# A change to a kernel

A Trainium2 kernel in raw Bass. Each change is traced through the code before it is run; then its result is given, and at the end why.

## The inputs

From the reference program:

~~~python
D_MODEL = 1024
BATCH = 1
SEQ = 256
DEPTH = 2
N_HEADS = 16
HEAD_DIM = D_MODEL // N_HEADS
N_MIXERS = 2
GRID_W = 64
NA_ROWS = 8
NA_COLS = 16
DIL_GROUPS = ((128, 1), (512, 4), (2048, 16))
N_GROUPS = len(DIL_GROUPS)
BAND_BLOCK = 128
D_FF = -(-8 * D_MODEL // (3 * 256)) * 256
RMS_EPS = 1e-6
NEG_INF = -1e30
N_A_LAYERS = (DEPTH + 1) // 2
N_B_LAYERS = DEPTH // 2
D_MIX = D_MODEL
GROUP_W = D_MIX // 4
HEAD_DIM_2 = 64
GLA_HEADS = GROUP_W // HEAD_DIM_2
GLA_GATE_RANK = 16
GLA_GATE_NORMALIZER = 16.0
GLA_CHUNK = 64
FOX_HEADS = GROUP_W // HEAD_DIM_2
FOX_BLOCK = 128
SSM_HEADS = GROUP_W // HEAD_DIM_2
SSM_HEAD_DIM = HEAD_DIM_2
SSM_GROUPS = 2
SSM_STATE = 128
SSM_CONV = 4
SSM_CHUNK = 128
SSM_XBC = GROUP_W + 2 * SSM_GROUPS * SSM_STATE
SC_GROUPS = 4
SC_CONV = 3
D_FF_2 = 2816
EPS = 1e-6
GLA_COLS = 4 * GROUP_W + GLA_GATE_RANK
FOX_COLS = 3 * GROUP_W + FOX_HEADS
SSM_COLS = GROUP_W + SSM_XBC + SSM_HEADS
SC_COLS = 3 * GROUP_W
_drawn_inputs = setup_inputs
def setup_inputs(seed=0):
    out = dict(first_inputs(seed))
    for name, value in second_inputs(seed + 1).items():
        if name != "x":
            out[name + "_2"] = value
    return out
def setup_inputs(seed=0):
    import zlib
    import numpy as np
    out = dict(_drawn_inputs(seed))
    spreads = {}
    factors = {'norm_ffn_post': 2.782,
     'ffn1_norm_2': 8.0,
     'mix_norm_2': 3.292,
     'gla_b_gate_2': 6.726,
     'gla_norm_2': 28.487,
     'fox_b_forget_2': 14.021,
     'fox_q_norm_2': 8.0,
     'fox_k_norm_2': 8.0,
     'fox_out_norm_2': 53.327,
     'ssm_conv_b_2': 19.191,
     'ssm_D_2': 26.72,
     'ssm_norm_2': 54.885,
     'sc_out_norm_2': 57.078,
     'ffn2_norm_2': 8.0}
    for name, (base, spread) in spreads.items():
        noise = np.random.default_rng([zlib.crc32(name.encode()), seed]).standard_normal(out[name].shape)
        drawn = base * np.exp(spread * noise) if base else spread * noise
        out[name] = jnp.asarray(drawn.astype(out[name].dtype))
    for name, factor in factors.items():
        out[name] = (out[name] * factor).astype(out[name].dtype)
    return out
~~~

## The kernel

This version passes the check below. Parts that the changes do not touch are left out, as marked.

~~~python
from contextlib import ExitStack
import numpy as np
from concourse import mybir
F32 = mybir.dt.float32
FR = mybir.dt.float32r
U32 = mybir.dt.uint32
ALU = mybir.AluOpType
ACT = mybir.ActivationFunctionType
AX = mybir.AxisListType
D = 1024
S = 256
FF = 2816
NF = FF // 128
NK = 8
NH = 16
RAW = 3
RING = 4
PW = 2048
# ... lines 19 to 26 left out
def plan():
    out = []
    def wide(name, layer, rows=8, col=0, cols=1024):
        step = PW // cols
# ... lines 31 to 96 left out
        self.at = {}
        self.known = False
    def up(self, *names):
        self.n += self.by
        for name in names:
            self.at[name if isinstance(name, tuple) else (name,)] = self.n
        return self.sem, self.by
    def of(self, *name):
        return self.sem, self.at[name] if self.known else 1
class Line:
    def __init__(self, on):
        self.on = on
        self.passed = {}
    def wait_ge(self, sem, n):
        if self.passed.get(sem.name, 0) < n:
            self.passed[sem.name] = n
            self.on.wait_ge(sem, n)
# ... lines 114 to 121 left out
BASE = [0, 16, 49, 89, 122, 155, 174, 207, 240, 259, 292]
TOK_FIRST = (1, 3, 4)
# ... lines 124 to 126 left out
def build(nc, w_all, x_in, w_gu, cst, dist, prm, post, rpb, out):
    ctx = ExitStack()
    with ctx:
# ... lines 130 to 137 left out
        rr_ = sb("rr", [128, 2])
# ... lines 139 to 141 left out
        rb = sb("rb", [128, S])
# ... lines 143 to 145 left out
        raw = [sb(f"raw{i}", [128, PW]) for i in range(RAW)]
        wh = [sb(f"wh{i}", [128, PW], FR) for i in range(RING)]
        wl = [sb(f"wl{i}", [128, PW], FR) for i in range(RING)]
# ... lines 149 to 158 left out
        AN = arena(att_of("n") + [("nV", [128, 2, D], F32), ("nq", [128, 4, 512], F32),
# ... lines 160 to 162 left out
        AD = arena([("doh", [128, NK, S], FR), ("dol", [128, NK, S], FR)] + att_of("d") +
# ... lines 164 to 191 left out
        NL, NFR = H["hSS"][:, 0, :].rearrange("p (t n) -> p t n", t=2), H["hSS"][:, 1, :]
        P = [ctx.enter_context(nc.psum_tensor(f"P{i}", [128, 512], F32)) for i in range(8)]
# ... lines 194 to 200 left out
        mm, tx, ta, th = (signal(n) for n in ("pe_proj", "pe_turn", "pe_att", "pe_mix"))
        hi, ax, aa, af, ah = (signal(n) for n in ("act_wh", "act_x", "act_att", "act_ffn", "act_mix"))
        lo, vx, va, vf, vh = (signal(n) for n in ("dve_wl", "dve_x", "dve_att", "dve_ffn", "dve_mix"))
# ... lines 204 to 209 left out
        def grp(ap, n):
            return ap.rearrange("p (a b) -> p a b", a=n)
# ... lines 212 to 219 left out
        TRI = cst_("tri", 512).rearrange("p (a b) -> p a b", a=2)
# ... lines 221 to 231 left out
        def halfs(hf):
            return slice(hf * 512, hf * 512 + 512)
        def toks(t):
            return slice(t * 128, t * 128 + 128)
        def far(ap):
            return ap.rearrange("p (j t) -> p t j", t=2)
        def near(ap):
            return ap.rearrange("p (t j) -> p t j", t=2)
        def tile(ap, t):
# ... lines 241 to 246 stand in the diff
            return (((7, 3), (5, 6), (0, 1), (2, 4)) if s in TOK_FIRST else ((0, 3), (1, 4), (7, 6), (2, 5)))[j % 4]
        SQJ = {0: AN["ntm"], 1: AN["nV"], 2: AF["fsj"], 3: AD["dsj"], 5: AF["fsj"], 6: H["hxn"], 8: AF["fsj"],
               9: H["hxn"]}
# ... lines 250 to 253 left out
        NPA, NTA = ([AN[n + str(h)] for h in range(2)] for n in ("npA", "ntA"))
        DPA, DTA = ([AD[n + str(h)] for h in range(2)] for n in ("dpA", "dtA"))
        def sp_program(e):
            q = Line(e)
            def fetch(m):
                if m >= RAW:
                    q.wait_ge(*hi.of(m - RAW))
                    q.wait_ge(*lo.of(m - RAW))
                w = width(m)
                q.on.dma_start(raw[m % RAW][:, 0:w], w_all[m, :, 0:w]).then_inc(*s_raw[m % RAW].up(m))
            def gain_row(s, gb):
                if s:
                    q.wait_ge(*mm.of("half", s - 1, 1, 1))
                    q.wait_ge(*vx.of("lo", s, 1, 7))
                    q.wait_ge(*ax.of("sq", s, 1, 1))
                q.on.dma_start(gb, post[POST[s]:POST[s] + 1, :].broadcast_to([128, D])).then_inc(*s_post.up(s))
# ... lines 270 to 305 left out
        def pe_program(e):
            t_ = Line(e)
            held = {}
            def claim(b):
                for sig, *name in held.pop(b, ()):
                    t_.wait_ge(*sig.of(*name))
            def mul(o, l, r, start, stop):
                return t_.on.matmul(o, l, r, start=start, stop=stop, skip_group_check=True)
# ... lines 314 to 328 left out
            def feat(s, m, b, c0=0, c1=8, between=None):
                n = 2 if PL[m][0] == "P" else 1
                h4 = wh[m % RING][:, 0:n * 1024].rearrange("p (j c n) -> p j c n", j=n, c=NK)
                l4 = wl[m % RING][:, 0:n * 1024].rearrange("p (j c n) -> p j c n", j=n, c=NK)
                if c0 == 0:
                    claim(b)
                t_.wait_ge(*hi.of(m))
                for j in range(n):
                    o = P[b][:, j * S:(j + 1) * S]
                    for c in range(c0, c1):
                        for t in range(2):
                            t_.wait_ge(*ax.of("hi", s, t, c))
                        mul(o, h4[:, j, c, :], xh[:, c, :], c == 0 and j == 0, False)
                        for t in range(2):
                            t_.wait_ge(*vx.of("lo", s, t, c))
                        mul(o, h4[:, j, c, :], xl[:, c, :], False, False)
                    t_.wait_ge(*lo.of(m))
                    for c in range(c0, c1):
                        k = mul(o, l4[:, j, c, :], xh[:, c, :], False, c == NK - 1)
                    if c1 == 8 and j == n - 1:
                        k.then_inc(*mm.up(("piece", m)))
                    if j == 0 and between is not None:
                        between()
            def beside(s, m, banks, c0=0, c1=8, low_first=False):
                h4 = wh[m % RING][:, :].rearrange("p (j c n) -> p j c n", j=2, c=NK)
                l4 = wl[m % RING][:, :].rearrange("p (j c n) -> p j c n", j=2, c=NK)
                def high(j, start, end):
# ... lines 356 to 358 left out
                    t_.wait_ge(*hi.of(m))
                    for c in range(c0, c1):
                        for t in range(2):
                            t_.wait_ge(*ax.of("hi", s, t, c))
                            t_.wait_ge(*vx.of("lo", s, t, c))
                        k = mul(P[b][:, :], h4[:, j, c, :], flat(xx[:, c, :, :]), start and c == 0, end and c == NK - 1)
                    return k
                def low(j, start, end):
# ... lines 367 to 369 left out
                    t_.wait_ge(*lo.of(m))
# ... lines 371 to 375 left out
                    one_(j, c0 == 0, False)
                for j in range(2):
# ... lines 378 to 396 stand in the diff
                w3 = wh[m % RING][:, 0:512].rearrange("p (c n) -> p c n", c=NK)
                claim(b)
                t_.wait_ge(*hi.of(m))
                t_.wait_ge(*lo.of(m))
                for c in range(NK):
                    k = mul(P[b][0:64, :], w3[:, c, :], flat(xx[:, c, :, :]), c == 0, c == NK - 1)
                k.then_inc(*mm.up(("piece", m)))
# ... lines 404 to 412 left out
            def block(s, m, i, c, t, banks, names=(), perm=False):
                step = 4 // len(banks)
                h3 = wh[m % RING][:, :].rearrange("p (c n) -> p c n", c=step)
                l3 = wl[m % RING][:, :].rearrange("p (c n) -> p c n", c=step)
                if m:
                    t_.wait_ge(*hi.of(m))
                for z in ((0, 1) if perm else (t,)):
                    t_.wait_ge(*ax.of("hi", s, z, c))
# ... lines 421 to 435 left out
            def tok(s, m, k0, banks, between=None, perm=False):
                step = 4 // len(banks[0])
# ... lines 438 to 456 left out
            def gates_first(s):
# ... lines 458 to 460 left out
                def part(p, t):
                    g, c0 = place[p]
                    for i in range(4):
                        names = [("tok", s, g, t)] if p % 2 and i == 3 else []
                        if t and i == 3:
                            names.append(("piece", m + p))
                        block(s, m + p, i, c0 + i, t, (banks[g][t],), names)
                        if t == 0:
                            border(s, 4 * p + i)
# ... lines 470 to 549 left out
            def scores_na(p):
                t_.wait_ge(*va.of("q", 0, p))
                for h in range(2):
                    claim(2 + h)
                for t in range(2):
                    for h in range(2):
                        q = AN["nq"][64 * h:64 * h + 64, p % 4, :]
                        k = mul(P[2 + h][:, t * S:(t + 1) * S], q[:, toks(t)], q[:, S:2 * S], True, True)
                k.then_inc(*ta.up(("s", 0, p)))
                for h in range(2):
                    held[2 + h] = [(va, "r", 0, p, h)]
            def probs(s, n, pA, banks, place):
                for h in range(2):
                    b = banks[h]
                    claim(b)
                    t_.wait_ge(*va.of("n", s, n, h))
                    for c in range(4):
                        k = t_.on.transpose(P[b][:, toks(place[c])], pA[h][:, toks(c)], ident)
# ... lines 568 to 574 stand in the diff
                    for h in range(2):
                        t_.wait_ge(*aa.of("c", 0, p, h))
                        k = mul(P[b][64 * h:64 * h + 64, 0:S], AN["nV"][:, y, (2 * p + h) * 64:(2 * p + h) * 64 + 64],
                                NTA[h][:, y * S:(y + 1) * S], y == 0, y == 1)
                k.then_inc(*ta.up(("o", 0, p)))
# ... lines 580 to 587 left out
            def opnd_att(s):
                oh, ol = (AN["noh"], AN["nol"]) if s == 0 else (AD["doh"], AD["dol"])
# ... lines 590 to 593 left out
            def values_start(banks):
                def high(m, i, t):
                    c = 2 * m + i
                    t_.wait_ge(*ax.of("hi", 0, t, c))
# ... lines 598 to 628 left out
            def na():
# ... lines 630 to 637 left out
                for i in range(4):
                    held[2 + i] = [(aa, "V", 0, i)]
                factors(0)
                for f in range(8):
                    def between():
                        if f >= 2:
                            probs_na(f - 2)
                        if f >= 1:
# ... lines 646 to 653 stand in the diff
                        scores_na(7)
                        values_na(5)
                    if i == 5:
# ... lines 657 to 663 left out
            def scores_dil(n):
                f, t = n // 2, n % 2
                t_.wait_ge(*va.of("q", 2, f, 2))
                for h in range(2):
                    claim(2 + h)
                for z in range(3):
                    for h in range(2):
                        q = AD["dq"][64 * h:64 * h + 64, (f % 2) * 3 + z, :]
                        if z == 0:
                            k = mul(P[2 + h][:, 0:256], q[:, toks(t)], q[:, S:2 * S], True, True)
                        else:
                            k = mul(P[2 + h][:, toks(z + 1)], q[:, toks(t)], q[:, S + t * 128:S + t * 128 + 128], True, True)
                k.then_inc(*ta.up(("s", 2, n)))
                for h in range(2):
                    held[2 + h] = [(va, "r", 2, n, h)]
            def probs_dil(n):
# ... lines 680 to 686 stand in the diff
                t_.wait_ge(*aa.of("V", 2, 2, 3))
                for y, v in enumerate((V_[:, 0, 0, :], V_[:, 0, 1, :], V_[:, 1, t, :], V_[:, 2, t, :])):
                    for h in range(2):
                        t_.wait_ge(*aa.of("c", 2, n, h))
                        k = mul(P[b][64 * h:64 * h + 64, toks(t)], v[:, (2 * f + h) * 64:(2 * f + h) * 64 + 64],
                                DTA[h][:, toks(y)], y == 0, y == 3)
                k.then_inc(*ta.up(("o", 2, n)))
                held[b] = [(vx, "ol", 2, f)]
            def dil():
                t_.wait_ge(*s_cst.of(0))
                b0 = BASE[2]
# ... lines 698 to 702 left out
                for z in (1, 2):
                    banks = ((6, 7), (3, 5)) if z == 1 else ((2, 4), (3, 5))
                    for m in range(4):
                        tok(2, b0 + 4 * z + m, 2 * m, banks, None, True)
                        if z == 1 and m == 0:
                            claim(0)
                            t_.wait_ge(*vx.of("rb", 2))
# ... lines 710 to 713 left out
                    for i in range(4):
                        held[banks[i // 2][i % 2]] = [(aa, "V", 2, z, i)]
                for f in range(8):
                    for z in range(3):
                        def between():
                            if f and z == 0:
                                if f >= 2:
                                    probs_dil(2 * f - 3)
# ... lines 722 to 729 stand in the diff
                            if f >= 2:
                                values_dil(2 * f - 3)
                def after(i, t):
                    if i == 0:
                        probs_dil(13)
                        scores_dil(14)
# ... lines 736 to 748 left out
            def hybrid(s):
# ... lines 750 to 753 left out
                ce, g3, g4, g5, vg, SS = H["hce"], H["hg3"], H["hg4"], H["hg5"], H["hvg"], H["hSS"]
# ... lines 755 to 773 left out
                def sums():
                    claim(7)
                    t_.wait_ge(*gh.of("a", s, 1))
                    for i in range(2):
                        mul(P[7][:, 4 * i:4 * i + 4], TRI[:, 0, 0:128], av[:, i, :], True, True)
# ... lines 779 to 790 stand in the diff
                        claim(b)
                        for h in range(4):
                            k = mul(P[b][:, toks(h)], av[:, t, h:h + 1].broadcast_to([128, 128]), TRI[:, 0, 0:128], True,
# ... lines 794 to 881 left out
                def gla_turn():
# ... lines 883 to 899 left out
                    k.then_inc(*th.up(("at", s)))
                    held[3] = [(vh, "at", s, 0)]
                    held[5] = [(vh, "at", s, 1)]
                def gla_state():
# ... lines 904 to 910 stand in the diff
                            col = (c // 2) * 256 + f * 128
                            k = mul(P[b][:, col:col + 128], H["hg1"][pb:pb + 64, t * 256 + f * 128:t * 256 + f * 128 + 128],
                                    vg[pb:pb + 64, t, toks(f)], True, True)
# ... lines 914 to 916 left out
                def gla_out():
                    claim(6)
                    t_.wait_ge(*vh.of("at", s, 1))
# ... lines 920 to 934 left out
                def flush(c):
                    b = YBANK[c]
                    claim(b)
                    t_.wait_ge(*vh.of("y", s, c))
                    for t in range(2):
                        for j in range(2):
                            k = t_.on.transpose(P[b][:, j * S + t * 128:j * S + t * 128 + 128],
                                                H["hy"][:, t, (c + j) * 128:(c + j + 1) * 128], ident)
                    k.then_inc(*th.up(("y", s, c)))
                    held[b] = [(vh, "yl", s, c)]
# ... lines 945 to 959 left out
                tok(s, m + 7, 4, ((6,), (0,)), iter_(middle))
                held[6] = [(ah, "vz", s, 0)]
# ... lines 962 to 971 stand in the diff
                    gla_turn()
                    values(1)
                tok(s, m + 10, 0, ((6,), (0,)), iter_(third))
# ... lines 975 to 984 stand in the diff
                    if i == 5:
                        claim(7)
# ... lines 987 to 1010 left out
        def act_program(e):
            a = Line(e)
            step = {"at": 0}
# ... lines 1014 to 1028 left out
            def ahead(m):
                while step["at"] <= min(m + 1, len(PL) - 1):
                    high(step["at"])
                    step["at"] += 1
# ... lines 1033 to 1166 left out
            def turned_probs(s, i, tA, bank, w):
# ... lines 1168 to 1170 left out
                a.on.activation(tA[:, 0:w], P[bank][:, 0:w], ACT.Copy).then_inc(*ah.up(("c", s, i)))
            def exps(s, n, pA, sm, rows, scale):
                for h in range(2):
                    a.wait_ge(*va.of("m", s, n, h))
                    if n >= 2:
                        a.wait_ge(*va.of("n", s, n - 2, h))
# ... lines 1177 to 1180 left out
                    k.then_inc(*aa.up(("e", s, n, h)))
            def both_probs(s, n, tA, banks):
                for h in range(2):
                    a.wait_ge(*ta.of("t", s, n, h))
                    if n:
                        a.wait_ge(*ta.of("o", s, n - 1))
# ... lines 1187 to 1196 stand in the diff
                exps(0, p, NPA, AN["nsmA"], ((0, 256), (256, 256)), 1.0)
            def probs_dil(n):
                both_probs(2, n, DTA, (4, 5) if n < 15 else (2, 3))
            def exps_dil(n):
                exps(2, n, DPA, AD["dsmA"], ((0, 512),), 0.125)
# ... lines 1202 to 1207 left out
            def na():
# ... lines 1209 to 1218 left out
                a.wait_ge(*gx.of("r", 0))
                a.wait_ge(*mm.of("piece", 3))
                for i in range(4):
# ... lines 1222 to 1234 stand in the diff
                        exps_na(7)
                        out_na(5)
                    if i == 5:
# ... lines 1238 to 1242 left out
            def dil():
                b0 = BASE[2]
# ... lines 1245 to 1247 left out
                for z in range(3):
# ... lines 1249 to 1255 left out
                    a.wait_ge(*mm.of("piece", b0 + 4 * z + 3))
                    banks = ((0, 1, 2, 4), (6, 7, 3, 5), (2, 4, 3, 5))[z]
                    for i in ((2, 3, 0, 1) if z == 1 else range(4)):
                        a.on.activation(AD["dV"][:, z, i // 2, halfs(i % 2)], P[banks[i]][:, :], ACT.Identity, bias=0.0,
# ... lines 1260 to 1275 stand in the diff
                        exps_dil(14)
                    if i == 3:
                        probs_dil(14)
                        exps_dil(15)
                        out_dil(6)
# ... lines 1281 to 1284 left out
                drain(2, b0 + 36, attend)
            def hybrid(s):
# ... lines 1287 to 1290 left out
                nacs, eac, den = hc3[:, 0:8], hc3[:, 8:16], hc3[:, 16:20]
                hvz, hvg, xb, cv, ce = H["hvz"], H["hvg"], H["hxb"], H["hcv"], H["hce"]
# ... lines 1293 to 1298 left out
                def flush(c):
                    names = {0: "gla_norm_2", 2: "fox_out_norm_2", 4: "ssm_norm_2"}
                    b = YBANK[c]
                    a.wait_ge(*th.of("y", s, c))
                    if c == 0:
                        a.wait_ge(*th.of("og", s))
                    for j in range(2):
                        n = a.on.activation(YOP[c][0][:, j * S:(j + 1) * S], P[b][:, j * S:(j + 1) * S], ACT.Identity,
                                            bias=0.0, scale=par(names[c], l, j))
                    n.then_inc(*ah.up(("yh", s, c)))
                def side(dst, m, banks, z):
# ... lines 1310 to 1345 left out
                a.wait_ge(*mm.of("piece", m + 5))
                a.wait_ge(*gx.of("r", s))
                for t in range(2):
                    a.on.activation(H["hqk"][:, t, :], P[4 + t][:, :], ACT.Identity, bias=0.0,
                                    scale=rr_[:, t:t + 1]).then_inc(*ah.up(("qk", s, t)))
                for t, sq in enumerate((H["hfq"], H["hfk"])):
                    a.wait_ge(*ah.of("qk", s, t))
# ... lines 1353 to 1355 left out
                a.on.activation(Xs[:, :], P[1][:, :], ACT.Copy).then_inc(*ah.up(("xs", s)))
                a.wait_ge(*th.of("bt", s))
                a.on.activation(Bt_[:, :], P[2][:, 0:256], ACT.Copy).then_inc(*ah.up(("bt", s)))
                root(sm[:, 80:96], nw[:, 2, 0:16], ah, gh.of("v", s, "qk"), "root", s, "qk")
                a.wait_ge(*vh.of("nacs", s))
                a.on.activation(eac, nacs, ACT.Exp, bias=0.0, scale=-1.0).then_inc(*ah.up(("eac", s)))
# ... lines 1362 to 1368 stand in the diff
                a.wait_ge(*th.of("gu", s))
                for f in range(2):
                    n = a.on.activation(g1[:, f * S:(f + 1) * S], P[1][:, f * S:(f + 1) * S], ACT.Identity,
                                        bias=par("gla_b_gate_2", l, f), scale=1.0)
# ... lines 1373 to 1378 left out
                a.on.activation(ST[:, :], P[4][:, 0:256], ACT.Copy).then_inc(*ah.up(("st", s)))
                a.wait_ge(*ah.of("g2a", s))
                a.on.activation(g2[:, :], g2[:, :], ACT.Exp, bias=0.0, scale=-1.0).then_inc(*ah.up(("g2e", s)))
                a.wait_ge(*ah.of("g2e", s))
                a.on.activation(g2[:, :], g2[:, :], ACT.Ln, bias=one, scale=1.0).then_inc(*ah.up(("g2l", s)))
                a.wait_ge(*mm.of("piece", m + 7))
                for t, b in enumerate((6, 0)):
                    a.on.activation(hvz[:, t, :], P[b][:, :], ACT.Identity, bias=0.0,
                                    scale=rr_[:, t:t + 1]).then_inc(*ah.up(("vz", s, t)))
# ... lines 1388 to 1390 left out
                a.on.activation(g3[:, :], g2[:, :], ACT.Exp, bias=0.0, scale=1.0 / 16).then_inc(*ah.up(("e3", s)))
                a.on.activation(g4[:, :], g2[:, :], ACT.Exp, bias=0.0, scale=-1.0 / 16).then_inc(*ah.up(("e4", s)))
# ... lines 1393 to 1395 left out
                a.on.activation(g5[:, :], g5[:, :], ACT.Exp, bias=0.0, scale=1.0 / 16).then_inc(*ah.up(("e5", s)))
# ... lines 1397 to 1405 left out
                a.on.activation(g1[:, :], P[1][:, :], ACT.Copy).then_inc(*ah.up(("ket", s)))
# ... lines 1407 to 1409 left out
                ahead(m + 13)
                root(sm[:, 104:112], nw[:, 3, 0:8], ah, gh.of("v", s, "o"), "root", s, "o")
# ... lines 1412 to 1418 stand in the diff
                a.wait_ge(*ah.of("vz", s, 1))
                a.on.activation(hvz[:, :, 256:512], hvz[:, :, 256:512], ACT.Silu).then_inc(*ah.up(("z", s, 1)))
# ... lines 1421 to 1471 left out
        def dve_program(e):
            v = Line(e)
            step = {"at": 0}
            def low(m):
                w, r, k = width(m), m % RAW, m % RING
                v.wait_ge(*hi.of(m))
                if m >= RING:
                    v.wait_ge(*mm.of("piece", m - RING))
                o, i, h = wl[k][:, 0:w], raw[r][:, 0:w], wh[k][:, 0:w]
                if PL[m][0] == "X":
# ... lines 1482 to 1487 stand in the diff
                    v.wait_ge(*hi.of(0, i, hf))
                    v.on.tensor_tensor(wl[0][:, n], raw[0][:, n], wh[0][:, n].bitcast(F32),
                                       ALU.subtract).then_inc(*lo.up((0, i, hf), (0,)))
                step["at"] = 1
            def ahead(m):
                while step["at"] <= min(m + 1, len(PL) - 1):
                    low(step["at"])
                    step["at"] += 1
            def enter(s):
                v.wait_ge(*mm.of("half", s - 1, 1, 1))
                v.wait_ge(*ax.of("sq", s, 1, 1))
            def turn(s, t, q):
                b = xbank(s, t, q)
                name, l = GAINS[s]
                v.wait_ge(*ax.of("hi", s, t, 4 * q + 3))
                for j in range(4):
                    c = 4 * q + j
                    v.on.scalar_tensor_tensor(xl[:, c, toks(t)], P[b][:, toks(j)], par(name, l, c),
                                              xh[:, c, toks(t)].bitcast(F32), ALU.mult,
                                              ALU.subtract).then_inc(*vx.up(("lo", s, t, c)))
            def factors(s, b=6):
                v.wait_ge(*tx.of("rb", s))
                v.on.tensor_copy(rb[:, :], P[b][:, 0:256]).then_inc(*vx.up(("rb", s)))
# ... lines 1511 to 1516 left out
            def add(s, hf, t, banks, scale):
# ... lines 1518 to 1540 left out
            def post_first(s, t, gb, tmp, banks):
                v.wait_ge(*ax.of("psq", s, 0, t))
                v.on.tensor_scalar(ss[:, 12 + t:13 + t], ss[:, 8 + t:9 + t], 1.0 / D, EPS, ALU.mult,
                                   ALU.add).then_inc(*vx.up(("pre", s, t)))
                gained(s, 0, t, gb, tmp, banks)
            def post_tile(s, t, gb, tmp, banks):
                vv, qq, dst = nw[:, 1, t:t + 1], nw[:, 1, 16 + t:17 + t], ss[:, 14 + t:15 + t]
                v.wait_ge(*ax.of("psq", s, 1, t))
                v.wait_ge(*vx.of("pre", s, t))
                v.on.scalar_tensor_tensor(vv, ss[:, 10 + t:11 + t], 1.0 / D, ss[:, 12 + t:13 + t], ALU.mult,
                                          ALU.add).then_inc(*vx.up(("pv", s, t)))
                gained(s, 1, t, gb, tmp, banks)
                v.wait_ge(*ax.of("proot", s, t))
# ... lines 1554 to 1557 left out
                v.on.scalar_tensor_tensor(dst, qq, 1.5, dst, ALU.add, ALU.mult).then_inc(*vx.up(("pr", s, t)))
                v.wait_ge(*vx.of("pr", s, t))
                for q in range(2):
                    v.wait_ge(*vx.of("free", s, q, t))
                    v.on.scalar_tensor_tensor(xs[:, t, halfs(q)], tmp[:, t, halfs(q)], dst, xs[:, t, halfs(q)], ALU.mult,
                                              ALU.add).then_inc(*vx.up(("x", s, q, t)))
            def post_end(s, gb, tmp, banks):
                m = BASE[s + 1]
                ahead(m)
# ... lines 1567 to 1577 stand in the diff
                ahead(m + 2)
            def gates_first(s):
                ahead(BASE[s] + 2)
                enter(s)
                v.wait_ge(*gx.of("r", s))
                ahead(BASE[s] + 4)
                for t in range(2):
                    v.wait_ge(*mm.of("tok", s, 1, t))
# ... lines 1586 to 1679 left out
            def both_scores(s, n, pA, sm, rows, bias, scale):
                v.wait_ge(*ta.of("s", s, n))
                nr = len(rows)
                for h in range(2):
# ... lines 1684 to 1691 left out
                    v.on.tensor_scalar(sm[:, q, 2:2 + nr], sm[:, q, 0:nr], -scale, None, ALU.mult).then_inc(*va.up(("m", s, n, h)))
            def shares(s, n, pA, sm, rows):
                nr = len(rows)
                for h in range(2):
                    q = n % 2 * 2 + h
                    v.wait_ge(*aa.of("e", s, n, h))
                    v.on.reciprocal(sm[:, q, 6:6 + nr], sm[:, q, 4:4 + nr]).then_inc(*va.up(("d", s, n, h)))
                    v.wait_ge(*va.of("d", s, n, h))
                    for z, (c0, w) in enumerate(rows):
                        k = v.on.tensor_scalar(pA[h][:, c0:c0 + w], pA[h][:, c0:c0 + w], sm[:, q, 6 + z:7 + z], None, ALU.mult)
                    k.then_inc(*va.up(("n", s, n, h)))
            def scores_na(p):
                v.wait_ge(*s_rpb[p // 2].of(0))
                def bias(h, z):
                    at = (2 * p + h) * 384 + 128 - 128 * z
                    return AN["nB"][:, at:at + 256]
                both_scores(0, p, NPA, AN["nsmA"], ((0, 256), (256, 256)), bias, 1.0)
            def shares_na(p):
                shares(0, p, NPA, AN["nsmA"], ((0, 256), (256, 256)))
            def scores_dil(n):
                v.wait_ge(*ga.of(n // 2 * 2 + 1))
                both_scores(2, n, DPA, AD["dsmA"], ((0, 512),),
                            lambda h, z: AD["dB"][:, n // 2 % 2 * 2 + h, n % 2 * 512:n % 2 * 512 + 512], 0.125)
            def shares_dil(n):
# ... lines 1716 to 1726 stand in the diff
                for i in range(16):
                    attend(i)
                    if i % 4 == 0:
                        ahead(min(m + i // 4 + 2, BASE[s + 1] - 1))
                post_end(s, gb, tmp, (0, 1, 4, 5))
            def na():
# ... lines 1733 to 1739 left out
                ahead(5)
                factors(0)
                rq = AN["nrb"]
# ... lines 1743 to 1760 stand in the diff
                    if i == 0:
                        scores_na(7)
                        out_na(5)
                    if i == 2:
                        shares_na(7)
# ... lines 1766 to 1769 left out
                drain(0, 12, attend, AN["ngb"], AN["ntm"])
            def dil():
                b0 = BASE[2]
                v.wait_ge(*s_cst.of(0))
                ahead(b0 + 4)
                factors(2, 3)
                ahead(b0 + 5)
                enter(2)
# ... lines 1778 to 1809 stand in the diff
                    if i == 1:
                        shares_dil(14)
                    if i == 3:
                        scores_dil(15)
                    if i == 4:
                        shares_dil(15)
                        out_dil(6)
                    if i == 9:
                        out_dil(7)
                drain(2, b0 + 36, attend, AD["dgb"], AD["dtmp"])
            def hybrid(s):
# ... lines 1821 to 1824 left out
                nacs, eac, den = hc3[:, 0:8], hc3[:, 8:16], hc3[:, 16:20]
                hvz, hvg, xb, cv, qk = H["hvz"], H["hvg"], H["hxb"], H["hcv"], H["hqk"]
                dtv = sm[:, 56:64].rearrange("p (t k) -> p t k", t=2)
                hp = H["hsmA"]
                qa, ka = flat(H["hqa"][:, :, :]), flat(H["hka"][:, :, :])
                def feat(dst, b, piece, name):
                    v.wait_ge(*mm.of("piece", piece))
                    v.wait_ge(*vx.of("rb", s))
                    v.on.tensor_tensor(dst, grp(P[b][:, :], 2), rb2, ALU.mult).then_inc(*vh.up(name))
                def couple(dst, m, banks, z):
                    for j, b in enumerate(banks):
                        v.wait_ge(*ah.of("side", s, z, j))
                        v.wait_ge(*mm.of("part", m, j))
                        v.on.tensor_tensor(dst[:, j, :], P[b][:, 0:S], dst[:, j, :], ALU.add).then_inc(*vh.up(("sum", s, z, j)))
                    v.wait_ge(*vh.of("sum", s, z, 1))
                    v.on.tensor_tensor(dst, dst, rb2, ALU.mult).then_inc(*vh.up((z, s)))
# ... lines 1841 to 1853 left out
                def flush(c):
                    names = {0: "gla_norm_2", 2: "fox_out_norm_2", 4: "ssm_norm_2"}
                    b = YBANK[c]
                    v.wait_ge(*ah.of("yh", s, c))
                    for j in range(2):
                        n = slice(j * S, (j + 1) * S)
                        k = v.on.scalar_tensor_tensor(YOP[c][1][:, n], P[b][:, n], par(names[c], l, j),
                                                      YOP[c][0][:, n].bitcast(F32), ALU.mult, ALU.subtract)
                    k.then_inc(*vh.up(("yl", s, c)))
# ... lines 1863 to 1927 left out
                v.on.tensor_tensor(den, P[7][:, 8:12], nacs[:, 0:4], ALU.add).then_inc(*vh.up(("den", s)))
# ... lines 1929 to 2090 left out
                g.on.tensor_tensor(ss[:, 4:6], ss[:, 0:2], ss[:, 2:4], ALU.add).then_inc(*gx.up(("sum", s)))
# ... lines 2092 to 2216 left out
def packed(inputs):
# ... lines 2218 to 2226 left out
    for m, d in enumerate(pl):
# ... lines 2228 to 2239 left out
        else:
            _, name, l, k, step, col, cols = d
# ... lines 2242 to 2254 left out
        both = np.concatenate([inputs["fox_b_forget_2"][l], inputs["ssm_dt_bias_2"][l]])
# ... lines 2256 to 2288 left out
~~~

## The check

Each version is built for the chip and then run in the instruction-level simulator with its race detector on. The run must end, and the outputs must be finite and agree with the reference within bounds. A version can fail by a data race, a semaphore race, a deadlock, NaN or inf, wrong values, a read of memory that it has not written, or a refusal by the build. The simulator fills memory that was never written with NaN and refuses most reads of bytes that still belong to an earlier tile.

## Change 1, to the kernel above

~~~diff
--- before.py
+++ after.py
@@ -241,6 +241,10 @@
             return far(ap)[:, t, :]
         def xbank(s, t, q):
             return 6 * (1 - t) + q if s == 0 else 6 + (q if s <= 4 else t)
+        def qbank(s, n):
+            return ((7, 0, 1) if s == 0 else (0, 1, 7))[n % 3]
+        def obank(f):
+            return 7 if f == 7 else 6
         def fbanks(s, j):
             if s == 7:
                 return ((0, 2), (1, 3), (7, 6), (4, 5))[j % 4] if j < NF - 1 else (1, 0)
@@ -378,19 +382,22 @@
                     k = other(j, False, True)
                     if c1 == 8:
                         k.then_inc(*mm.up(("piece", m) if j else ("gate", m)))
-            def couple(s, m, banks, z, between=None):
+            def couple(s, m, banks, sig, names, between=None):
                 h4 = wh[m % RING][:, :].rearrange("p (j c n) -> p j c n", j=2, c=NK)
                 l4 = wl[m % RING][:, :].rearrange("p (j c n) -> p j c n", j=2, c=NK)
                 for j, b in enumerate(banks):
                     claim(b)
                     t_.wait_ge(*hi.of(m))
                     for c in range(NK):
+                        for t in range(2):
+                            t_.wait_ge(*ax.of("hi", s, t, c))
+                            t_.wait_ge(*vx.of("lo", s, t, c))
                         mul(P[b][:, :], h4[:, j, c, :], flat(xx[:, c, :, :]), c == 0, False)
                     t_.wait_ge(*lo.of(m))
                     for c in range(NK):
                         k = mul(P[b][:, 0:S], l4[:, j, c, :], xh[:, c, :], False, c == NK - 1)
                     k.then_inc(*mm.up(("part", m, j), *([("piece", m)] if j else ())))
-                    held[b] = [(vh, "sum", s, z, j)]
+                    held[b] = [(sig, "sum", s, *names, j)]
                     if j == 0 and between is not None:
                         between()
             def narrow(s, m, b):
@@ -568,7 +575,7 @@
                     k.then_inc(*ta.up(("t", s, n, h)))
                     held[b] = [(aa, "c", s, n, h)]
             def values_na(p):
-                b = 6 + p % 2
+                b = obank(p)
                 claim(b)
                 t_.wait_ge(*aa.of("V", 0, 3))
                 for y in range(2):
@@ -646,8 +653,7 @@
                             scores_na(f - 1)
                         if f >= 3:
                             values_na(f - 3)
-                    feat(0, 4 + f, f % 2, 0, 8, between)
-                    held[f % 2] = [(va, "q", 0, f)]
+                    couple(0, 4 + f, [qbank(0, 2 * f + j) for j in range(2)], va, (f,), between)
                 def after(i, t):
                     if i == 0:
                         probs_na(6)
@@ -680,7 +686,7 @@
                 probs(2, n, DPA, (4, 5) if n < 15 else (2, 3), (0, 1, 2, 3))
             def values_dil(n):
                 f, t = n // 2, n % 2
-                b = 6 + f % 2
+                b = obank(f)
                 V_ = AD["dV"]
                 if t == 0:
                     claim(b)
@@ -722,8 +728,7 @@
                                 scores_dil(2 * f - 2)
                                 if f >= 2:
                                     values_dil(2 * f - 4)
-                        feat(2, b0 + 12 + 3 * f + z, (3 * f + z) % 2, 0, 8, between)
-                        held[(3 * f + z) % 2] = [(va, "q", 2, f, z)]
+                        couple(2, b0 + 12 + 3 * f + z, [qbank(2, 2 * (3 * f + z) + j) for j in range(2)], va, (f, z), between)
                         if f and z == 1:
                             probs_dil(2 * f - 2)
                             scores_dil(2 * f - 1)
@@ -779,12 +784,12 @@
                     k = mul(P[7][:, 8:12], TRI[:, 0, 128:256], av[:, 0, :], True, True)
                     k.then_inc(*th.up(("acs", s)))
                     held[7] = [(vh, "den", s)]
-                    claim(2)
+                    claim(3)
                     t_.wait_ge(*gh.of("nlf", s, 1))
-                    mul(P[2][:, 256:512], NL[:, 0, :], TRI[:, 0, :], True, False)
-                    k = mul(P[2][:, 384:512], NL[:, 1, :], TRI[:, 1, 128:256], False, True)
+                    mul(P[3][:, 0:256], NL[:, 0, :], TRI[:, 0, :], True, False)
+                    k = mul(P[3][:, 128:256], NL[:, 1, :], TRI[:, 1, 128:256], False, True)
                     k.then_inc(*th.up(("nF", s)))
-                    held[2] = [(ah, "nF", s)]
+                    held[3] = [(ah, "nF", s)]
                 def decays():
                     for t in range(2):
                         b = 3 + t
@@ -904,7 +909,7 @@
                     claim(3)
                     claim(5)
                     t_.wait_ge(*ah.of("ket", s))
-                    t_.wait_ge(*ah.of("vg", s, 1))
+                    t_.wait_ge(*ah.of("gv", s, 1))
                     for f in range(2):
                         for c in range(3):
                             b, pb, t = (3, 5)[c % 2], 64 * (c % 2), c // 2
@@ -962,10 +967,10 @@
                 held[0] = [(ah, "vz", s, 1)]
                 ssd_out()
                 scores(0)
-                couple(s, m + 8, (2, 6), "qa")
+                couple(s, m + 8, (2, 6), vh, ("qa",))
                 probs(0)
                 scores(1)
-                couple(s, m + 9, (1, 7), "ka")
+                couple(s, m + 9, (1, 7), vh, ("ka",))
                 probs(1)
                 values(0)
                 def third():
@@ -975,10 +980,10 @@
                 tok(s, m + 11, 4, ((6,), (0,)))
                 held[6] = [(ah, "vg", s, 0)]
                 held[0] = [(ah, "vg", s, 1)]
-                couple(s, m + 12, (1, 2), "hd0", gla_state)
+                couple(s, m + 12, (1, 2), vh, ("hd0",), gla_state)
                 flush(2)
-                couple(s, m + 13, (7, 0), "hd1", gla_out)
-                couple(s, m + 14, (3, 5), "hd2", lambda: flush(4))
+                couple(s, m + 13, (7, 0), vh, ("hd1",), gla_out)
+                couple(s, m + 14, (3, 5), vh, ("hd2",), lambda: flush(4))
                 def after(i, t):
                     if i == 0:
                         flush(0)
@@ -1187,10 +1192,25 @@
                     a.on.activation(tA[h][:, :], P[banks[h]][:, :], ACT.Copy).then_inc(*aa.up(("c", s, n, h)))
             def out_na(p):
                 a.wait_ge(*ta.of("o", 0, p))
-                a.on.activation(AN["noh"][:, p, :], P[6 + p % 2][:, 0:S], ACT.Copy).then_inc(*ax.up(("oh", 0, p)))
+                a.on.activation(AN["noh"][:, p, :], P[obank(p)][:, 0:S], ACT.Copy).then_inc(*ax.up(("oh", 0, p)))
+            def side_na(f, j):
+                a.wait_ge(*mm.of("part", 4 + f, j))
+                if f >= 4:
+                    a.wait_ge(*ta.of("s", 0, f - 4))
+                a.on.activation(AN["nq"][:, f % 4, j * S:(j + 1) * S], P[qbank(0, 2 * f + j)][:, S:2 * S],
+                                ACT.Copy).then_inc(*aa.up(("side", 0, f, j)))
+            def side_dil(f, z, j):
+                a.wait_ge(*mm.of("part", BASE[2] + 12 + 3 * f + z, j))
+                if f >= 2:
+                    a.wait_ge(*ta.of("s", 2, 2 * f - 3))
+                o = AD["dq"][:, (f % 2) * 3 + z, j * S:(j + 1) * S]
+                i = P[qbank(2, 2 * (3 * f + z) + j)][:, S:2 * S]
+                if z or j == 0:
+                    o, i = near(o), far(i)
+                a.on.activation(o, i, ACT.Copy).then_inc(*aa.up(("side", 2, f, z, j)))
             def out_dil(f):
                 a.wait_ge(*ta.of("o", 2, 2 * f + 1))
-                a.on.activation(far(AD["doh"][:, f, :]), near(P[6 + f % 2][:, 0:S]), ACT.Copy).then_inc(*ax.up(("oh", 2, f)))
+                a.on.activation(far(AD["doh"][:, f, :]), near(P[obank(f)][:, 0:S]), ACT.Copy).then_inc(*ax.up(("oh", 2, f)))
             def probs_na(p):
                 both_probs(0, p, NTA, (4, 5) if p < 7 else (2, 3))
             def exps_na(p):
@@ -1222,13 +1242,15 @@
                     a.on.activation(AN["nV"][:, i // 2, halfs(i % 2)], P[2 + i][:, :], ACT.Identity, bias=0.0,
                                     scale=rr_[:, i // 2:i // 2 + 1]).then_inc(*aa.up(("V", 0, i)))
                 for f in range(8):
-                    ahead(f + 6)
+                    side_na(f, 0)
                     if f >= 2:
                         probs_na(f - 2)
                     if f >= 1:
                         exps_na(f - 1)
+                    side_na(f, 1)
                     if f >= 3:
                         out_na(f - 3)
+                    ahead(f + 6)
                 def attend(i):
                     if i == 0:
                         probs_na(6)
@@ -1260,16 +1282,21 @@
                                         scale=(rp_ if z else rr_)[:, i // 2:i // 2 + 1]).then_inc(*aa.up(("V", 2, z, i)))
                 for f in range(8):
                     for z in range(3):
-                        ahead(b0 + 12 + 3 * f + z + 2)
+                        if z == 0:
+                            ahead(b0 + 12 + 3 * f + z + 2)
+                        if f >= 2 and z == 2:
+                            out_dil(f - 2)
+                        side_dil(f, z, 0)
                         if f >= 2 and z == 0:
                             probs_dil(2 * f - 3)
                         if f and z == 0:
                             exps_dil(2 * f - 2)
+                        if z:
+                            ahead(b0 + 12 + 3 * f + z + 2)
+                        side_dil(f, z, 1)
                         if f and z == 1:
                             probs_dil(2 * f - 2)
                             exps_dil(2 * f - 1)
-                        if f >= 2 and z == 2:
-                            out_dil(f - 2)
                 def attend(i):
                     if i == 0:
                         probs_dil(13)
@@ -1362,7 +1389,7 @@
                 a.wait_ge(*vh.of("den", s))
                 a.on.activation(den, den, ACT.Exp).then_inc(*ah.up(("den", s)))
                 a.wait_ge(*th.of("nF", s))
-                a.on.activation(NFR, P[2][:, 256:512], ACT.Copy).then_inc(*ah.up(("nF", s)))
+                a.on.activation(NFR, P[3][:, 0:256], ACT.Copy).then_inc(*ah.up(("nF", s)))
                 ahead(m + 9)
                 a.wait_ge(*vh.of("lsum", s, 0))
                 a.on.activation(LS[:, halfs(0)], LS[:, halfs(0)], ACT.Exp).then_inc(*ah.up(("ls", s, 0)))
@@ -1412,7 +1439,8 @@
                 a.on.preload_act_table_set(SILU)
                 a.wait_ge(*mm.of("piece", m + 11))
                 for t, b in enumerate((6, 0)):
-                    a.on.activation(hvg[:, t, 0:256], P[b][:, 0:256], ACT.Identity, bias=0.0, scale=rr_[:, t:t + 1])
+                    a.on.activation(hvg[:, t, 0:256], P[b][:, 0:256], ACT.Identity, bias=0.0,
+                                    scale=rr_[:, t:t + 1]).then_inc(*ah.up(("gv", s, t)))
                 for t, b in enumerate((6, 0)):
                     a.on.activation(hvg[:, t, 256:512], P[b][:, 256:512], ACT.Silu, bias=0.0,
                                     scale=rr_[:, t:t + 1]).then_inc(*ah.up(("vg", s, t)))
@@ -1482,6 +1510,14 @@
                     both = wh[k][:, 0:2 * w].rearrange("p (c n) -> p c n", c=NK)
                     o, i, h = both[:, :, 32:64], grp(i, NK), both[:, :, 0:32]
                 v.on.tensor_tensor(o, i, h.bitcast(F32), ALU.subtract).then_inc(*lo.up(m))
+            def half_low(m, hf):
+                k, n = m % RING, slice(hf * 1024, hf * 1024 + 1024)
+                v.wait_ge(*hi.of(m))
+                if m >= RING:
+                    v.wait_ge(*mm.of("piece", m - RING))
+                v.on.tensor_tensor(wl[k][:, n], raw[m % RAW][:, n], wh[k][:, n].bitcast(F32),
+                                   ALU.subtract).then_inc(*lo.up((m, hf), (m,)))
+                step["at"] = m + 1
             def first_low(i):
                 for hf in range(2):
                     n = slice(i * 1024 + hf * 512, i * 1024 + hf * 512 + 512)
@@ -1567,11 +1603,15 @@
                 if s not in TOK_FIRST:
                     post_first(s, 0, gb, tmp, banks)
                 post_tile(s, 0, gb, tmp, banks)
+                if s not in TOK_FIRST:
+                    half_low(m + 2, 0)
                 turn(s + 1, 0, 0)
                 turn(s + 1, 0, 1)
                 if s not in TOK_FIRST:
                     post_first(s, 1, gb, tmp, banks)
-                ahead(m + 1)
+                    half_low(m + 2, 1)
+                else:
+                    ahead(m + 1)
                 post_tile(s, 1, gb, tmp, banks)
                 turn(s + 1, 1, 0)
                 turn(s + 1, 1, 1)
@@ -1716,11 +1756,11 @@
                 shares(2, n, DPA, AD["dsmA"], ((0, 512),))
             def out_na(p):
                 v.wait_ge(*ax.of("oh", 0, p))
-                v.on.tensor_tensor(AN["nol"][:, p, :], P[6 + p % 2][:, 0:S], AN["noh"][:, p, :].bitcast(F32),
+                v.on.tensor_tensor(AN["nol"][:, p, :], P[obank(p)][:, 0:S], AN["noh"][:, p, :].bitcast(F32),
                                    ALU.subtract).then_inc(*vx.up(("ol", 0, p)))
             def out_dil(f):
                 v.wait_ge(*ax.of("oh", 2, f))
-                v.on.tensor_tensor(far(AD["dol"][:, f, :]), near(P[6 + f % 2][:, 0:S]), far(AD["doh"][:, f, :].bitcast(F32)),
+                v.on.tensor_tensor(far(AD["dol"][:, f, :]), near(P[obank(f)][:, 0:S]), far(AD["doh"][:, f, :].bitcast(F32)),
                                    ALU.subtract).then_inc(*vx.up(("ol", 2, f)))
             def drain(s, m, attend, gb, tmp):
                 ahead(m + 2)
@@ -1743,18 +1783,23 @@
                 v.wait_ge(*vx.of("rb", 0))
                 v.on.tensor_scalar(rq[:, 0, :], rb[:, :], 0.125, None, ALU.mult)
                 v.on.tensor_copy(rq[:, 1, :], rb[:, :]).then_inc(*va.up(("rq", 0)))
-                for f in range(8):
-                    if f >= 1:
-                        ahead(f + 6)
-                        scores_na(f - 1)
-                    v.wait_ge(*mm.of("piece", 4 + f))
+                def part(f, j):
+                    o = AN["nq"][:, f % 4, j * S:(j + 1) * S]
+                    v.wait_ge(*aa.of("side", 0, f, j))
+                    v.wait_ge(*mm.of("part", 4 + f, j))
+                    v.on.tensor_tensor(o, P[qbank(0, 2 * f + j)][:, 0:S], o, ALU.add).then_inc(*va.up(("sum", 0, f, j)))
                     v.wait_ge(*va.of("rq", 0))
-                    if f >= 4:
-                        v.wait_ge(*ta.of("s", 0, f - 4))
-                    v.on.tensor_tensor(grp(AN["nq"][:, f % 4, :], 2), grp(P[f % 2][:, :], 2), rq[:, :, :],
-                                       ALU.mult).then_inc(*va.up(("q", 0, f)))
-                    if f >= 1:
-                        shares_na(f - 1)
+                    v.wait_ge(*va.of("sum", 0, f, j))
+                    v.on.tensor_tensor(o, o, rq[:, j, :], ALU.mult).then_inc(*va.up(("q", 0, f) if j else ("q0", 0, f)))
+                part(0, 0)
+                part(0, 1)
+                ahead(6)
+                for f in range(1, 8):
+                    part(f, 0)
+                    scores_na(f - 1)
+                    ahead(f + 5)
+                    shares_na(f - 1)
+                    part(f, 1)
                     if f >= 3:
                         out_na(f - 3)
                 def attend(i):
@@ -1778,32 +1823,37 @@
                 v.wait_ge(*tx.of("rr", 2))
                 v.on.tensor_copy(rp_[:, :], P[0][:, 0:2]).then_inc(*vx.up(("rr", 2)))
                 ahead(b0 + 13)
+                def part(f, z, j):
+                    o = AD["dq"][:, (f % 2) * 3 + z, j * S:(j + 1) * S]
+                    i, r = P[qbank(2, 2 * (3 * f + z) + j)][:, 0:S], rb[:, :]
+                    if z or j == 0:
+                        o, i, r = near(o), far(i), far(r)
+                    v.wait_ge(*aa.of("side", 2, f, z, j))
+                    v.wait_ge(*mm.of("part", b0 + 12 + 3 * f + z, j))
+                    v.on.tensor_tensor(o, i, o, ALU.add).then_inc(*va.up(("sum", 2, f, z, j)))
+                    v.wait_ge(*va.of("sum", 2, f, z, j))
+                    v.on.tensor_tensor(o, o, r, ALU.mult).then_inc(*va.up(("q", 2, f, z) if j else ("q0", 2, f, z)))
                 for f in range(8):
                     for z in range(3):
-                        ahead(b0 + 12 + 3 * f + z + 2)
+                        m = b0 + 12 + 3 * f + z
+                        if z == 0:
+                            ahead(m + 2)
+                        if f and z == 1:
+                            shares_dil(2 * f - 2)
+                        part(f, z, 0)
                         if f and z == 0:
                             scores_dil(2 * f - 2)
-                        if f and z == 1:
-                            shares_dil(2 * f - 2)
-                        v.wait_ge(*mm.of("piece", b0 + 12 + 3 * f + z))
-                        if f >= 2:
-                            v.wait_ge(*ta.of("s", 2, 2 * f - 3))
-                        qk, b = AD["dq"][:, (f % 2) * 3 + z, :], (3 * f + z) % 2
-                        if z:
-                            o = qk.rearrange("p (a t j) -> p a t j", a=2, t=2)
-                            i = P[b][:, :].rearrange("p (a j t) -> p a t j", a=2, t=2)
-                            r = far(rb[:, :]).unsqueeze(1).broadcast_to([128, 2, 2, 128])
-                            v.on.tensor_tensor(o, i, r, ALU.mult).then_inc(*va.up(("q", 2, f, z)))
-                        else:
-                            v.on.tensor_tensor(near(qk[:, 0:S]), far(P[b][:, 0:S]), far(rb[:, :]), ALU.mult)
-                            v.on.tensor_tensor(qk[:, S:2 * S], P[b][:, S:2 * S], rb[:, :],
-                                               ALU.mult).then_inc(*va.up(("q", 2, f, z)))
-                        if f and z == 1:
-                            scores_dil(2 * f - 1)
+                        if z == 1:
+                            ahead(m + 2)
                         if f and z == 2:
                             shares_dil(2 * f - 1)
                         if f >= 2 and z == 2:
                             out_dil(f - 2)
+                        part(f, z, 1)
+                        if f and z == 1:
+                            scores_dil(2 * f - 1)
+                        if z == 2:
+                            ahead(m + 2)
                 def attend(i):
                     if i == 0:
                         scores_dil(14)
~~~

### Trace

1. Inventory, in diff order.
- `qbank`, `obank`: bank choosers over 7/0/1 and 6/7.
- PE `couple`: signal and names become arguments; `hi`/`lo` waits per c are added.
- `values_na`, `values_dil`: output bank becomes `obank`.
- NA and dilated loops: `feat` on banks 0/1 becomes `couple` on three rotating banks.
- Hybrid `sums`: nF moves from P[2][256:512] to P[3][0:256].
- `gla_state`: waits `gv` instead of `vg`; three kinds of `couple` call are respelled.
- ACT: `side_na`, `side_dil`, loop order, nF source, `gv` increment.
- DVE: `half_low`, `post_end`, `out_*`, `part`, both loop orders.

2. Does `couple` compute what `feat` did? `mul(P[b][:, :], h4.., flat(xx[:, c, :, :]), c == 0, False)` puts h·xh in columns 0:256 and h·xl in 256:512. The low product adds into 0:S with start False, on columns whose bits are set. Adding the halves gives the three products of `feat`. The output is 512 fp32, one bank. The first matmul alone starts the group.

3. Names. The NA call passes `va, (f,)`, so the held entry is ("sum", 0, f, j); `part` increments ("sum", 0, f, j). Dilated: ("sum", 2, f, z, j) on both sides. Hybrid: ("sum", s, "qa", j) matches `("sum", s, z, j)`. PE's `("part", m, j)` is what `side_*` and `part` wait on. PE scores wait "q", incremented at j=1; "q0" is an earlier count of the same in-order signal.

4. NA banks. n=2f+j: f=0 → 7,0; f=1 → 1,7; f=2 → 0,1; f=3 → 7,0; f=7 → 1,7. Each claim waits for the sum of n-3. Output is on 6 for p=0..6 and 7 for p=7. `values_na(7)` claims 7, held by ("sum",0,7,1). Bank 7 never carries an output while the loop runs. The final holders of 6 and 7 are `ol` 6 and `ol` 7, as they were.

5. Can the single output bank deadlock NA? PE in trip f=4, between halves: `values_na(1)` claims 6 and needs ol(0). DVE makes it in `out_na(0)` at the end of trip 3, after `part(3,1)`. That needs ACT `side_na(3,1)` and PE part (7,1), both before trip 4. ACT `out_na(0)` follows `side_na(3,1)` and needs o(0), issued by PE inside trip 3. No cycle. In the tail, `values_na(6)` needs ol(5); DVE and ACT both do `out_na(5)` at i==0, after PE's `values_na(5)` at i==0.

6. NA middle trip, f=4. ACT: side(4,0), probs(2), exps(3), side(4,1), out(1), ahead(10). DVE: part(4,0), scores(3), ahead(9), shares(3), part(4,1), out(1). exps(3) needs m(3), which DVE makes after part(4,0), needing only side(4,0). shares(3) needs e(3); part(4,1) needs side(4,1), after exps(3). The chain closes. DVE ahead(9) reaches low(10), needing hi(10): ACT's ahead(9) at the end of trip 3 gives it. piece(6) is trip 2.

7. NA first trip. DVE does part(0,0), part(0,1), then ahead(6) for low(7); ACT ahead(6) follows side(0,1), which waits on PE only. Pieces 4 to 6 have lows from the earlier `ahead(5)`. Last trip: DVE reaches low 13; drain's `ahead(m + 2)` with m=12 supplies 14 and 15, and piece 11 is the last couple.

8. Is `nq` overwritten early? ACT writes slot f%4 after `ta.of("s", 0, f - 4)`, which itself followed va "q" of f-4. DVE adds after `aa.of("side", ...)` and multiplies after its own sum wait. Both closed by semaphores, as VectorE needs for a same-engine read-after-write. One PSUM input and one SBUF input is legal.

9. Bank collision under the PSUM page of the Trainium skill (any two engines in one bank and quadrant collide, reads included): ACT reads the bank after PE's part; DVE reads only after ACT's side count; PE rewrites after sum. Closed for each bank.

10. Dilated banks: z=0 → 0,1; z=1 → 7,0; z=2 → 1,7 for every f. First claims cover V's holder on bank 7, `held[banks[i // 2][i % 2]]`. Bank 0 received the `rr` write; its holder is in left-out lines, but bank 0 was also the first projection bank before the change.

11. Dilated middle trip, f=3. z=0: ACT ahead, side(3,0,0), probs(3), exps(4), side(3,0,1). DVE ahead, part(3,0,0), scores(4), part(3,0,1). PE between: probs(3), scores(4), values(2). probs(3) needs n(3), shared at trip 2, z=2. values(2) claims 6 for ol(0), made at trip 2, z=2. z=1: DVE shares(4), part 0, ahead, part 1, scores(5); ACT side 0, ahead, side 1, probs(4), exps(5). The ahead on DVE needs hi from ACT's ahead, after side 0 only. z=2: ACT out_dil(1) needs o(3), issued by PE after z=1; then side 0. DVE part 0, shares(5), out(1), part 1, ahead. Raw slots: ACT's high(m+3) needs lo(m), done trips before. No cycle.

12. Last trip: f=7 does out_dil(5) at z=2, so `values_dil(12)` on 6 has its holder. `values_dil(14)` takes 7, held by ("sum",2,7,2,1); both t parts go to the same bank. `dq` slots (f%2)*3+z are guarded by s(2f-3), the second score of f-2.

13. Layout. Old z>0 permuted both halves; old z=0 permuted q alone. New `if z or j == 0` does this in `side_dil` and `part`, with r permuted alike. Shapes are [128,2,128] throughout. NA uses `rq[:, j, :]`, so the 0.125 stays on q. ACT's first write of `dq` comes after part b0+12, whose matmuls waited on all of x for s=2, and after ACT's own V evacuations.

14. nF on bank 3. Same TRI columns, start then accumulate. `decays` claims 3 and now waits for ah "nF", which ACT issues after vh "den". Could DVE need a decay before "den"? `den` is fed by P[7] and nacs; ACT's own order is den, nF, then lsum. DVE's lsum lines are left out, so this is a remaining risk. Bank 2 keeps its earlier holder for `couple(s, m + 8, (2, 6)...)`. PE writes and ACT source agree on P[3][:, 0:256].

15. `gv`: gla_state reads `vg[..., toks(f)]`, f<2, columns 0:256, written by the two `gv` activations. Banks 6 and 0 stay held by "vg". Columns 256:512 are disjoint. Closed.

16. `half_low`: `drain` calls post_end for s=0 and 2, m+2 = 18 and 91, in feed-forward layers; TOK_FIRST holds 1, 3, 4. After `ahead(m)` step is m+2; both halves leave m+3; `ahead(m + 2)` does m+3. The name (m,) ends on the second half. wl slot waits piece m-2. Does hi(m+2) come in time? Half 0 is moved ahead of turn(s+1,0) and post_first(s,1); ACT's lines are left out. A cycle would need ACT to wait, before high(m+2), on those lows or `pre`; t=0's hi needs neither. Piece types are left out, though a token-first layer's tiles fill 2048 columns in `block`.

17. Weighing: no certain fault. The riskiest new access is ACT's write of `nq`/`dq` with DVE's in-place add, closed by `ta.of("s", ...)` and `aa.of("side", ...)`. Residual doubt is a cycle through bank 3 or half_low in unseen order. The forecast is a pass.

Verdict before the run: it passes the check (chance of passing: 80 in 100).

### Result

The version passed the check. It also gave the right result on a Trainium2 chip.

## Why change 1 passed

A near version failed with a data race:

~~~text
PsumBankConflict: PSUM bank conflict (core 0): DVE READ(P7) and the earlier PE WRITE(P7) both use PSUM bank 7, partitions 0-31, and nothing orders them: the earlier instruction is PE instruction #5271 and engine DVE is only synchronized with PE instructions through #5269.
Prior Instruction I-14038 :  PE Matmult out=[dt.float32@P7_set+384:[[512, 128], [1, 128]]] in=[dt.float32@C_set+512:[[1666, 128], [1, 128]], dt.float32@hSS_set+128:[[768, 128], [1, 128]]] start_tensor_calc=False stop_tensor_calc=True tile_size=(128, 128) tile_position=(0, 0)  update:S[pe_mix]++1
[cut]
~~~

From that version to this one:

~~~diff
--- before.py
+++ after.py
@@ -784,9 +784,11 @@
                     k = mul(P[7][:, 8:12], TRI[:, 0, 128:256], av[:, 0, :], True, True)
                     k.then_inc(*th.up(("acs", s)))
+                    held[7] = [(vh, "den", s)]
+                    claim(3)
                     t_.wait_ge(*gh.of("nlf", s, 1))
-                    mul(P[7][:, 256:512], NL[:, 0, :], TRI[:, 0, :], True, False)
-                    k = mul(P[7][:, 384:512], NL[:, 1, :], TRI[:, 1, 128:256], False, True)
+                    mul(P[3][:, 0:256], NL[:, 0, :], TRI[:, 0, :], True, False)
+                    k = mul(P[3][:, 128:256], NL[:, 1, :], TRI[:, 1, 128:256], False, True)
                     k.then_inc(*th.up(("nF", s)))
-                    held[7] = [(vh, "den", s), (ah, "nF", s)]
+                    held[3] = [(ah, "nF", s)]
                 def decays():
                     for t in range(2):
@@ -1388,5 +1390,5 @@
                 a.on.activation(den, den, ACT.Exp).then_inc(*ah.up(("den", s)))
                 a.wait_ge(*th.of("nF", s))
-                a.on.activation(NFR, P[7][:, 256:512], ACT.Copy).then_inc(*ah.up(("nF", s)))
+                a.on.activation(NFR, P[3][:, 0:256], ACT.Copy).then_inc(*ah.up(("nF", s)))
                 ahead(m + 9)
                 a.wait_ge(*vh.of("lsum", s, 0))
~~~

The place most likely to break is hybrid `sums()`. PE writes `P[7][:, 8:12]` and increments ("acs", s). DVE then reads that bank, for instance in `v.on.tensor_tensor(den, P[7][:, 8:12], nacs[:, 0:4], ALU.add)`.

The near version also put nF into bank 7, with `mul(P[7][:, 384:512], NL[:, 1, :], ...)`. Its hold on "den" stood after those matmuls, so it ordered only later writers. The message names this write: `P7_set+384`, PE #5271. DVE is ordered only through #5269, likely the acs matmul, which leaves both nF matmuls free to run beside the read. The DVE instruction is not printed; it is likely `den` or a neighbouring read of the sums. Columns 256:512 do not overlap 8:12, but the PSUM skill page makes bank and quadrant the unit of collision, and the message agrees. On a chip this pair would risk wrong data and an error status; not run there.

Here `held[7] = [(vh, "den", s)]` directly follows acs, and nF goes to `P[3][:, 0:256]` after `claim(3)`. ACT copies bank 3 after `th.of("nF", s)`. `held[3] = [(ah, "nF", s)]` makes `decays()` wait for that copy. No nF write touches bank 7 while DVE reads it.

The trace in hindsight. The forecast was right. Steps 4 to 12, the bank rotations and loop orders, carried it, and their numbers recount correctly. Step 14 checked bank 3's writer, reader and holder, but never asked what nF beside DVE's read of the acs sums would do, which is the near version's fault.

Step 13 is false in "Shapes are [128,2,128] throughout": at z=0, j=1 `near` and `far` are skipped and the operands are [128,256].

Step 10 (bank 0's earlier holder), step 14 (DVE's lsum order, bank 2's holder) and step 16 (ACT's order, piece types) rested on left-out lines. Step 16 also weighed `half_low` only for s=0 and 2, though `post_end` takes that branch for every s outside 1, 3 and 4, and its other callers are left out. The pass settles the doubts about a cycle through bank 3 or `half_low`.

To carry over. When a matmul result moves to another PSUM bank, list the reads by other engines still open on that bank, whatever their columns. Check that a wait, not only a hold recorded after the write, orders the new matmul against each of them.
